# A change to a kernel

A Trainium2 kernel in raw Bass. Each change is traced through the code before it is run; then its result is given, and at the end why.

## The inputs

From the reference program:

~~~python
D_MODEL = 1024
BATCH = 1
SEQ = 512
DEPTH = 1
PLE_DIM = 256
HEAD_DIM = 64
MOBA_HEADS = 8
MOBA_BLOCK = 256
MOBA_TOPK = 3
MOBA_Q_CHUNK = 16
DIFF_HEADS = 4
DIFF_V_DIM = 2 * HEAD_DIM
ROPE_THETA = 500000.0
ROPE_DIM = HEAD_DIM // 4
DENSE_Q_BLOCK = 128
EPS = 1e-6
MOBA_W = MOBA_HEADS * HEAD_DIM
DIFF_QK_W = DIFF_HEADS * 2 * HEAD_DIM
DIFF_W = DIFF_HEADS * DIFF_V_DIM
MIX_W = MOBA_W + DIFF_W
SPLIT_SIZES = (MOBA_W, MOBA_W, MOBA_W, DIFF_QK_W, DIFF_QK_W, DIFF_W, MIX_W)
PROJ_W = sum(SPLIT_SIZES)
kernel_name = "hybrid_moba_diffattn_gated_ple"
_drawn_inputs = setup_inputs
def setup_inputs(seed: int = 0) -> dict:
    key = jax.random.key(seed)
    ks = jax.random.split(key, 14)
    f32 = jnp.float32
    nrm = lambda k, shape, s: jax.random.normal(k, shape, f32) * s
    return {
        "x": nrm(ks[0], (BATCH, SEQ, D_MODEL), 1.0),
        "p": nrm(ks[1], (DEPTH, BATCH, SEQ, PLE_DIM), 1.0),
        "w_in": nrm(ks[2], (DEPTH, D_MODEL, PROJ_W), D_MODEL ** -0.5),
        "w_out": nrm(ks[3], (DEPTH, MIX_W, D_MODEL), MIX_W ** -0.5),
        "g_mix": 1.0 + nrm(ks[4], (DEPTH, D_MODEL), 0.02),
        "diff_lq1": nrm(ks[5], (DEPTH, HEAD_DIM), 0.1),
        "diff_lk1": nrm(ks[6], (DEPTH, HEAD_DIM), 0.1),
        "diff_lq2": nrm(ks[7], (DEPTH, HEAD_DIM), 0.1),
        "diff_lk2": nrm(ks[8], (DEPTH, HEAD_DIM), 0.1),
        "g_subln": 1.0 + nrm(ks[9], (DEPTH, DIFF_V_DIM), 0.02),
        "w_ple": nrm(ks[10], (DEPTH, PLE_DIM, D_MODEL), PLE_DIM ** -0.5),
        "w_ple_gate": nrm(ks[11], (DEPTH, D_MODEL, D_MODEL), D_MODEL ** -0.5),
        "g_ple": 1.0 + nrm(ks[12], (DEPTH, D_MODEL), 0.02),
        "g_final": 1.0 + nrm(ks[13], (D_MODEL,), 0.02),
    }
def setup_inputs(seed=0):
    import zlib
    import numpy as np
    out = dict(_drawn_inputs(seed))
    spreads = {}
    factors = {'g_mix': 4.607,
     'diff_lq1': 200.0,
     'diff_lq2': 3.226,
     'diff_lk2': 4.96,
     'g_subln': 24.585,
     'g_ple': 200.0,
     'g_final': 20.62,
     'p': 3.633,
     'w_ple': 3.626,
     'w_ple_gate': 5.163}
    for name, (base, spread) in spreads.items():
        noise = np.random.default_rng([zlib.crc32(name.encode()), seed]).standard_normal(out[name].shape)
        drawn = base * np.exp(spread * noise) if base else spread * noise
        out[name] = __import__('jax').numpy.asarray(drawn.astype(out[name].dtype))
    for name, factor in factors.items():
        out[name] = (out[name] * factor).astype(out[name].dtype)
    return out
~~~

## The kernel

This version passes the check below. Parts that the changes do not touch are left out, as marked.

~~~python
import numpy as np
import concourse.bass as bass
from concourse import mybir
from concourse.alu_op_type import AluOpType as ALU
from contextlib import ExitStack
D_MODEL, SEQ, PLE_DIM, HEAD_DIM = 1024, 512, 256, 64
MOBA_HEADS, MOBA_BLOCK, MOBA_TOPK, DIFF_HEADS = 8, 256, 3, 4
ROPE_THETA, ROPE_DIM = 500000.0, 16
EPS = 1e-6
LAMBDA_INIT = 0.8 - 0.6 * 1.0
P = 128
assert min(MOBA_TOPK, SEQ // MOBA_BLOCK) == SEQ // MOBA_BLOCK
def build_program(nc, x_t, x, p_t, w_in, w_out, w_gate, w_ple, g_mix, g_ple, g_subln, g_final, lams,
# ... lines 14 to 17 left out
    KT = D_MODEL // P
    ST = SEQ // P
    NU = D_MODEL // P
    MOBA_UNITS = MOBA_HEADS * HEAD_DIM // P
    NH = D_MODEL // SEQ
    HALF = HEAD_DIM
    Q, K, Z, V = range(4)
# ... lines 25 to 29 left out
    SCALE = float(HEAD_DIM) ** -0.5
    T_IN = 0
    T_PLE = T_IN + 4 * NU
    T_P = T_PLE + 2
    T_OUT = T_P + 1
    T_GATE = T_OUT + NH * KT // 2
    T_ALL = T_GATE + NH * KT // 2
    RAW = 4
    ctx = ExitStack()
    with ctx:
        def sb(name, shape, dt=f32):
            return ctx.enter_context(nc.sbuf_tensor(name, shape, dt))
        def sem(name):
            return ctx.enter_context(nc.semaphore(name))
        wsplit = sb("wsplit", [P, 4, 2, 1024], f32r)
# ... lines 45 to 54 stand in the diff
                  wsplit[:, :, :, :].rearrange("p a s c -> p (a s c)")]
        wgate_n = [csplit[:, 0:8192], wsplit[:, :, :, :].rearrange("p a s c -> p (a s c)")]
# ... lines 57 to 63 left out
        raw = sb("raw", [P, RAW, 1024])
        hbuf = sb("hbuf", [P, 4096])
        tbuf = sb("tbuf", [P, 4096])
        xt_raw = hbuf[:, :].rearrange("p (k c) -> p k c", k=KT)
        probs = hbuf[:, 0:2560].rearrange("p (m c) -> p m c", m=2)
        zbuf = hbuf[:, 2560:4096].rearrange("p (b c) -> p b c", b=3)
        h = hbuf[:, :].rearrange("p (s d) -> p s d", s=ST)
        shuf = tbuf[:, 0:1024].rearrange("p (b c) -> p b c", b=2)
        rot = tbuf[:, 1024:2048].rearrange("p (b c) -> p b c", b=2)
        rope_r = tbuf[:, 2048:3072].rearrange("p (b c) -> p b c", b=2)
        rstd = tbuf[:, 3072:3584]
        ztanh = tbuf[:, 3584:4096]
        pe = tbuf[:, :].rearrange("p (s d) -> p s d", s=ST)
# ... lines 77 to 83 stand in the diff
        gm = sb("gm", [P, KT])
        gp = sb("gp", [P, KT])
        gs = sb("gs", [P, 1])
        gs8 = sb("gs8", [P, 1])
        lam_in = sb("lam_in", [P, 4, HEAD_DIM])
        lam_pr = sb("lam_pr", [P, 2, HEAD_DIM])
# ... lines 90 to 96 stand in the diff
        rinv = sb("rinv", [P, ST, 2])
        ssq = sb("ssq", [P, ST, 2])
        ssa = sb("ssa", [P, ST])
        hrs = sb("hrs", [P, ST])
        fsq = sb("fsq", [P, ST, 2])
        fsa = sb("fsa", [P, ST])
        frs = sb("frs", [P, ST])
        def ps(name):
            return ctx.enter_context(nc.psum_tensor(name, [P, 2, SEQ], f32))
        pj, sc, tr, ou = ps("pj"), ps("sc"), ps("tr"), ps("ou")
# ... lines 107 to 137 stand in the diff
            for first, to, stride, n in pt_blocks(step):
                src = tr[:, :, first * P:(first + n) * P].rearrange("p m (b c) -> p m b c", b=n)
                dst = store.rearrange("p m (b c) -> p m b c", c=P)[:, :, to:to + stride * (n - 1) + 1:stride, :]
# ... lines 141 to 152 left out
            return ITEMS.index((kind, n, t))
        block = ctx.enter_context(nc.Block())
        @block.sync
        def _(sp):
            def load_tile(j):
# ... lines 158 to 163 stand in the diff
                    src = w_ple[(j - T_PLE) * P:(j - T_PLE + 1) * P, :]
                elif j < T_OUT:
                    dst, src = halves, p_t.rearrange("(k p) c -> p k c", k=2)
                else:
                    w, t = (w_out, j - T_OUT) if j < T_GATE else (w_gate, j - T_GATE)
                    n, c = divmod(t, KT // 2)
# ... lines 170 to 177 stand in the diff
            for j in range(T_GATE, T_ALL):
                load_tile(j)
            for t in range(ST):
                sp.wait_ge(f_out, t + 1)
                sp.dma_start(out[t * P:(t + 1) * P, :], h[:, t, :]).then_inc(stored, 16)
            sp.wait_ge(stored, 16 * ST)
        @block.tensor
        def _(pe_eng):
# ... lines 186 to 197 stand in the diff
                    mm(o, w_h, usplit[:, 1, kt, :], start=False, stop=False)
                    last = mm(o, w_l, usplit[:, 0, kt, :], start=False, stop=kt == KT - 1)
# ... lines 200 to 206 stand in the diff
                    c = 0
                    for q in STEP_TILES[step]:
# ... lines 209 to 213 left out
                last.then_inc(scores, 1)
# ... lines 215 to 234 left out
            def weigh_values(u):
# ... lines 236 to 240 left out
                for m in range(2 if moba else 1):
                    for kt in range(ST):
# ... lines 243 to 250 left out
                        else:
                            mm(o, vsplit[:, kt, 0:P], ph, start=first, stop=False)
# ... lines 253 to 261 stand in the diff
                    pe_eng.wait_ge(w_lo, T_OUT)
                if g < 2:
                    pe_eng.wait_ge(pj_read, 4 * NU - 1 + g)
                else:
                    pe_eng.wait_ge(pe_read, g - 1)
                o = pj[:, g % 2, :]
# ... lines 268 to 296 left out
                    last.then_inc(item, 1)
            def mix_out(i, kts):
                n = ITEMS[i][1]
                if kts[0] == 0:
                    bank_free(i)
                pe_eng.wait_ge(w_lo, T_OUT + n * KT // 2 + kts[-1] // 2 + 1)
                pe_eng.wait_ge(y_lo, kts[-1] + 1)
                accumulate(i, ysplit, wout_n[n], kts)
            def turn_h(i):
                _, n, t = ITEMS[i]
                bank_free(i)
                pe_eng.wait_ge(h_read, nth(number("out", n, t)))
                for b in range(4):
                    c = n * SEQ + b * P
                    last = nc.tensor.transpose(banks[BANK[i]][:, b * P:(b + 1) * P], h[:, t, c:c + P], ident)
                last.then_inc(item, 1)
            def gate(i):
                _, n, t = ITEMS[i]
                bank_free(i)
                pe_eng.wait_ge(w_lo, T_GATE + (n + 1) * KT // 2)
                pe_eng.wait_ge(ht_lo, nth(number("turn", 1, t)))
                accumulate(i, usplit, wgate_n[n], range(KT))
            for u in range(NU):
# ... lines 320 to 335 stand in the diff
                    weigh_values(u - 2)
                project(u, V)
# ... lines 338 to 342 left out
                if u >= 1:
# ... lines 344 to 349 stand in the diff
            turn_probs(NU - 2, 2)
# ... lines 351 to 359 left out
            mix_out(0, range(0, 2))
# ... lines 361 to 371 stand in the diff
                mix_out(i, range(7, 8))
# ... lines 373 to 379 left out
        @block.scalar
# ... lines 381 to 387 stand in the diff
                    act.wait_ge(item, 1 + number("out", 1, 3))
                elif j >= T_GATE:
                    act.wait_ge(pv, NU)
                elif j >= T_OUT + KT // 2:
                    act.wait_ge(pe_mm, ST * NH)
                elif j >= T_OUT:
                    act.wait_ge(proj, 4 * NU)
                hi = split_target(j)[0]
                if j < T_GATE:
                    A(hi, raw[:, j % RAW, :], ACT.Copy).then_inc(w_hi, 1)
                else:
                    for k in range(2):
                        kt = 2 * ((j - T_GATE) % (KT // 2)) + k
                        last = A(hi[:, k * SEQ:(k + 1) * SEQ], raw[:, j % RAW, k * SEQ:(k + 1) * SEQ], ACT.Copy, scale=gp[:, kt:kt + 1])
                    last.then_inc(w_hi, 1)
            def exponentials(u, step):
                act.wait_ge(maxes, 3 * u + step + 1)
                if u:
                    act.wait_ge(ptrans, 3 * u + step - 2)
                c = 0
                for q in STEP_TILES[step]:
                    n = (q + 1) * P
                    for m in range(2):
                        last = A(probs[:, m, STEP_COL[step] + c:STEP_COL[step] + c + n], sc[:, m, c:c + n], ACT.Exp,
                                 bias=nmax[:, q, m:m + 1], accum_out=rsum[:, q, m:m + 1])
                    c += n
                last.then_inc(exps, 1)
            def probs_hi(u, step):
                act.wait_ge(ptrans, 3 * u + step + 1)
                if step == 0 and u:
                    act.wait_ge(pv, u)
# ... lines 419 to 435 stand in the diff
                    act.wait_ge(pv, u)
                if u < MOBA_UNITS:
                    dst = vsplit[:, :, :].rearrange("p k (m i d) -> p k m i d", m=2, i=2)[:, :, :, 0, :]
                    src = ou[:, 0, :].rearrange("p (k m d) -> p k m d", k=ST, m=2)
                else:
                    dst = vsplit[:, :, 0:P]
                    src = ou[:, 0, :].rearrange("p (k d) -> p k d", k=ST)
                A(dst, src, ACT.Copy).then_inc(v_hi, 1)
            def output_copy(u):
                act.wait_ge(pv, u + 1)
                if u < MOBA_UNITS:
                    if u:
                        act.wait_ge(o_read, u)
                    A(o_tmp[0:HALF, :], ou[HALF:P, 0, :], ACT.Copy)
                    A(o_tmp[HALF:P, :], ou[0:HALF, 1, :], ACT.Copy).then_inc(o_half, 1)
# ... lines 451 to 459 stand in the diff
                    act.wait_ge(z_done, u)
                A(ztanh, zbuf[:, u % 3, :], ACT.Tanh).then_inc(z_tanh, 1)
            def y_round(u):
                act.wait_ge(y_ready, u + 1)
                A(ysplit[:, 0, u, :], o_sb[:, :], ACT.Copy).then_inc(y_hi, 1)
            def embed_read(g):
                t, n = divmod(g, NH)
                act.wait_ge(pe_mm, g + 1)
                if g == 0:
                    act.wait_ge(qk_lo, NU)
                    act.wait_ge(pj_read, 4 * NU)
                A(pe[:, t, n * SEQ:(n + 1) * SEQ], pj[:, g % 2, :], ACT.Copy, scale=0.5).then_inc(pe_read, 1)
            def h_square(k):
                _, n, t = [x for x in ITEMS if x[0] == "out"][k]
# ... lines 474 to 480 stand in the diff
                act.wait_ge(item, i + 1)
                A(usplit[:, 0, 4 * n:4 * n + 4, t * P:(t + 1) * P], banks[BANK[i]].rearrange("p (b c) -> p b c", b=4),
                  ACT.Copy).then_inc(ht_hi, 1)
            def gate_tanh(k):
# ... lines 485 to 492 left out
                A((o_sb, o_tmp)[k % 2][:, :], banks[BANK[i]], ACT.Tanh, scale=hrs[:, t:t + 1]).then_inc(g_tanh, 1)
            def f_square(k):
# ... lines 495 to 503 stand in the diff
            act.dma_start(lam_in[:, :, :], lams.partition_broadcast(P)).then_inc(small_in, 16)
            act.dma_start(gp[:, :], g_ple).then_inc(small_in, 16)
            act.dma_start(gs[:, :], g_subln).then_inc(small_in, 16)
# ... lines 507 to 554 stand in the diff
            y_round(NU - 3)
            embed_read(2)
            weights_hi(T_OUT)
            exponentials(NU - 1, 0)
            embed_read(3)
            probs_hi(NU - 2, 2)
            weights_hi(T_OUT + 1)
            embed_read(4)
            exponentials(NU - 1, 1)
            embed_read(5)
            output_copy(NU - 2)
# ... lines 566 to 572 stand in the diff
            weights_hi(T_OUT + 3)
# ... lines 574 to 580 stand in the diff
                weights_hi(j)
# ... lines 582 to 599 left out
        @block.vector
        def _(dve):
            V_ = nc.vector
            def weights_lo(j):
                dve.wait_ge(w_hi, j + 1)
                hi, lo = split_target(j)
                if j < T_GATE:
                    V_.tensor_tensor(lo, raw[:, j % RAW, :], hi.bitcast(f32), ALU.subtract).then_inc(w_lo, 1)
                else:
                    for k in range(2):
                        kt, c = 2 * ((j - T_GATE) % (KT // 2)) + k, slice(k * SEQ, (k + 1) * SEQ)
                        last = V_.scalar_tensor_tensor(lo[:, c], raw[:, j % RAW, c], gp[:, kt:kt + 1], hi[:, c].bitcast(f32),
                                                       ALU.mult, ALU.subtract)
                    last.then_inc(w_lo, 1)
            def rope_start(u, t):
                n = 2 * u + t
# ... lines 616 to 630 stand in the diff
            def v_scale(u):
# ... lines 632 to 638 stand in the diff
                d = sc[:, :, 0:SEQ].rearrange("p m (b c) -> p m b c", c=P)
                if step == 0:
                    for m in range(2):
                        last = V_.tensor_tensor(d[:, m, 0:3:2, :], d[:, m, 0:3:2, :], mask.unsqueeze(1).broadcast_to([P, 2, P]), ALU.add)
                    last.then_inc(masked, 1)
                else:
                    b = STEP_W[step] // P - 1
                    V_.tensor_tensor(d[:, :, b, :], d[:, :, b, :], mask.unsqueeze(1).broadcast_to([P, 2, P]), ALU.add).then_inc(masked, 1)
                dve.wait_ge(masked, n + 1)
                c = 0
                for q in STEP_TILES[step]:
                    last = V_.tensor_reduce(nmax[:, q, :], sc[:, :, c:c + (q + 1) * P], AX.X, ALU.max, negate=True)
                    c += (q + 1) * P
                last.then_inc(maxes, 1)
# ... lines 653 to 673 left out
            def probs_lo(u, step):
                dve.wait_ge(p_hi, 3 * u + step + 1)
                moba = u < MOBA_UNITS
# ... lines 677 to 692 stand in the diff
                    v = vsplit[:, :, :].rearrange("p k (m i d) -> p k m i d", m=2, i=2)
                    src = ou[:, 0, :].rearrange("p (k m d) -> p k m d", k=ST, m=2)
                    for m in range(2):
                        last = V_.tensor_tensor(v[:, :, m, 1, :], src[:, :, m, :], v[:, :, m, 0, :].bitcast(f32), ALU.subtract)
                    last.then_inc(v_lo, 1)
                else:
                    src = ou[:, 0, :].rearrange("p (k d) -> p k d", k=ST)
                    V_.tensor_tensor(vsplit[:, :, P:2 * P], src, vsplit[:, :, 0:P].bitcast(f32), ALU.subtract).then_inc(v_lo, 1)
            def output_sum(u):
                dve.wait_ge(o_half, u + 1)
                if u:
                    dve.wait_ge(y_lo, u)
                V_.tensor_tensor(o_sb[0:HALF, :], ou[0:HALF, 0, :], o_tmp[0:HALF, :], ALU.add)
# ... lines 706 to 717 stand in the diff
            def residual(k):
# ... lines 719 to 724 left out
                V_.tensor_tensor(h[:, t, c], banks[BANK[i]], h[:, t, c], ALU.add).then_inc(h_read, 1)
            def h_turned_lo(k):
# ... lines 727 to 730 left out
                V_.tensor_tensor(usplit[:, 1, a[1], a[2]], banks[BANK[i]].rearrange("p (b c) -> p b c", b=4),
                                 usplit[:, 0, a[1], a[2]].bitcast(f32), ALU.subtract).then_inc(ht_lo, 1)
            def gate_add(k):
# ... lines 734 to 736 left out
                V_.scalar_tensor_tensor(g, g, 1.0, pe[:, t, c], ALU.add, ALU.mult).then_inc(g_mul, 1)
                dve.wait_ge(g_mul, k + 1)
                V_.tensor_tensor(h[:, t, c], h[:, t, c], g, ALU.add).then_inc(g_add, 1)
# ... lines 740 to 769 stand in the diff
            last.then_inc(tab_done, 1)
            dve.wait_ge(tab_done, 1)
            def inverses(u, step):
                reciprocals(u, step)
# ... lines 774 to 796 stand in the diff
                    maxima(u - 1, 1)
# ... lines 798 to 804 stand in the diff
                    probs_lo(u - 1, 0)
                    values_lo(u - 1)
# ... lines 807 to 815 stand in the diff
            maxima(NU - 1, 0)
            inverses(NU - 1, 0)
            probs_lo(NU - 2, 2)
            weights_lo(T_OUT + 1)
            maxima(NU - 1, 1)
            inverses(NU - 1, 1)
            maxima(NU - 1, 2)
            probs_lo(NU - 1, 0)
            inverses(NU - 1, 2)
# ... lines 825 to 834 stand in the diff
            for j in range(T_OUT + 6, T_GATE):
# ... lines 836 to 856 left out
        def _(pool):
            G = nc.gpsimd
            own = [0]
            def link(ins):
                own[0] += 1
                ins.then_inc(pool_own, 1)
                pool.wait_ge(pool_own, own[0])
# ... lines 864 to 868 left out
            def normalise(u, step):
                n = 3 * u + step
                moba = u < MOBA_UNITS
                pool.wait_ge(recips, n + 1 if moba else 2 * n + 2 - STEPS * MOBA_UNITS)
                c = STEP_COL[step]
                for q in STEP_TILES[step]:
                    w = slice(c, c + (q + 1) * P)
                    for m in (0, 1) if moba else (1,):
                        last = G.tensor_scalar(probs[:, m, w], probs[:, m, w], rinv[:, q, m:m + 1], 1.0, ALU.mult, ALU.mult)
                    c += (q + 1) * P
                last.then_inc(probs_ready if moba else weighted, 1)
# ... lines 880 to 886 left out
            def inverse_rms(to, a, b, tmp, done, half):
                link(G.tensor_tensor(tmp, a, b, ALU.add))
                link(G.tensor_scalar(tmp, tmp, 1.0 / D_MODEL, EPS, ALU.mult, ALU.add))
                if half:
                    link(G.tensor_tensor(tmp, tmp, mhalf[:, 0:tmp.shape[1]], ALU.pow))
                    G.tensor_scalar(to, tmp, 0.5, 1.0, ALU.mult, ALU.mult).then_inc(done, 1)
                else:
                    G.tensor_tensor(to, tmp, mhalf[:, 0:tmp.shape[1]], ALU.pow).then_inc(done, 1)
            for kt in range(1, KT, 2):
                pool.wait_ge(u_lo, kt + 1)
# ... lines 897 to 909 stand in the diff
                    normalise(u - 1, 1)
                if u - 2 >= MOBA_UNITS:
# ... lines 912 to 917 stand in the diff
            for t in range(ST):
                pool.wait_ge(f_sq, ST + t + 1)
                inverse_rms(frs[:, t:t + 1], fsq[:, t, 0:1], fsq[:, t, 1:2], fsa[:, t:t + 1], f_rstd, False)
def kernel(**inputs):
# ... lines 922 to 930 left out
    w_in = np.stack([w[:, :, c:c + P] for c in starts])
    w_in = w_in.reshape(units, 4, D_MODEL // P, P, P).transpose(0, 3, 1, 2, 4)
# ... lines 933 to 955 left out
~~~

## The check

Each version is built for the chip and then run in the instruction-level simulator with its race detector on. The run must end, and the outputs must be finite and agree with the reference within bounds. A version can fail by a data race, a semaphore race, a deadlock, NaN or inf, wrong values, a read of memory that it has not written, or a refusal by the build. The simulator fills memory that was never written with NaN and refuses most reads of bytes that still belong to an earlier tile. The race detector takes semaphore waits and drains, with what follows from them, as order. Queue order serves between TensorE's matmuls and transposes, except in the row-tile case below; on another engine it does not order a compute instruction's write after an earlier compute instruction's read, whatever the distance. It also counts as data races, when nothing orders them, two engines on one PSUM bank and 32-partition quadrant, reads included; two matmuls from different row tiles of one tiling mode into one bank and quadrant; and two Pool instructions in which different Q7 cores both read or both write the same 16 partitions, the cores being counted from each operand's start partition. A wait on an engine's compute instruction covers its earlier compute instructions. Most reads of SBUF or PSUM bytes last written under another tensor's name are refused, padding included.

## Change 1, to the kernel above

~~~diff
--- before.py
+++ after.py
@@ -45,10 +45,12 @@
         usplit = sb("usplit", [P, 2, KT, SEQ], f32r)
         csplit = sb("csplit", [P, 9216], f32r)
         ysplit = sb("ysplit", [P, 2, NU, SEQ], f32r)
+        qksplit = sb("qksplit", [P, 2, 2, SEQ], f32r)
         vsplit = sb("vsplit", [P, ST, 2 * P], f32r)
         pt_hi = csplit[:, 0:3072].rearrange("p (m c) -> p m c", m=2)
         pt_lo = csplit[:, 3072:6144].rearrange("p (m c) -> p m c", m=2)
         qs = csplit[:, 6144:7168].rearrange("p (m c) -> p m c", m=2)
+        kst = csplit[:, 7168:9216].rearrange("p (i m c) -> p i m c", i=2, m=2)
         k_hi = csplit[:, 7168:8192].rearrange("p (m c) -> p m c", m=2)
         k_lo = csplit[:, 8192:9216].rearrange("p (m c) -> p m c", m=2)
         wout_n = [usplit[:, :, :, :].rearrange("p s k c -> p (s k c)"),
@@ -77,7 +79,7 @@
         v_t = sb("v_t", [P, SEQ])
         o_sb = sb("o_sb", [P, SEQ])
         o_tmp = sb("o_tmp", [P, SEQ])
-        sq = sb("sq", [P, 2, SEQ])
+        xsum = sb("xsum", [P, SEQ])
         gfin = sb("gfin", [P, D_MODEL])
         cst = sb("cst", [P, 3 * P])
         ident, mask, ones = cst[:, 0:P], cst[:, P:2 * P], cst[:, 2 * P:3 * P]
@@ -90,7 +92,7 @@
         lam_s = sb("lam_s", [P, 2])
         lam_e = sb("lam_e", [P, 2])
         nlam = sb("nlam", [P, 1])
-        eps = sb("eps", [P, 1])
+        rms4 = sb("rms4", [P, ST])
         mhalf = sb("mhalf", [P, ST])
         nmax = sb("nmax", [P, ST, 2])
         rsum = sb("rsum", [P, ST, 2])
@@ -107,31 +109,32 @@
         banks = [pj[:, 0, :], pj[:, 1, :], sc[:, 0, :], sc[:, 1, :],
                  tr[:, 0, :], tr[:, 1, :], ou[:, 0, :], ou[:, 1, :]]
         raw_in = [sem(f"raw_in{i}") for i in range(RAW)]
+        w0_in = [sem(f"w0_in{i}") for i in range(4)]
         xt_in = [sem(f"xt_in{k}") for k in range(KT)]
         x_in = [sem(f"x_in{t}") for t in range(ST)]
-        gm_in, small_in, cst_in, rope_in, stored = [sem(n) for n in "gm_in small_in cst_in rope_in stored".split()]
-        u_hi, u_lo, x_sq, x_sum, x_ms, x_std, x_rstd, tab_done = [
-            sem(n) for n in "u_hi u_lo x_sq x_sum x_ms x_std x_rstd tab_done".split()]
-        lam_prod, lam_sum, lam_exp, lam_done, gs_done, set_done = [
-            sem(n) for n in "lam_prod lam_sum lam_exp lam_done gs_done set_done".split()]
-        w_hi, w_lo, proj, pj_read, turned, roped, qk_hi, qk_lo = [
-            sem(n) for n in "w_hi w_lo proj pj_read turned roped qk_hi qk_lo".split()]
+        gm_in, w0_hi, w0_lo, small_in, cst_in, rope_in, stored = [sem(n) for n in "gm_in w0_hi w0_lo small_in cst_in rope_in stored".split()]
+        u_hi, u_lo, x_sq, x_sum, x_ms, x_mean, x_rstd, x_wide, x_bc, rstd_done, tab_done = [
+            sem(n) for n in "u_hi u_lo x_sq x_sum x_ms x_mean x_rstd x_wide x_bc rstd_done tab_done".split()]
+        lam_prod, lam_sum, lam_exp, lam_done, gs_done = [
+            sem(n) for n in "lam_prod lam_sum lam_exp lam_done gs_done".split()]
+        w_hi, w_lo, proj, pj_read, turned, roped, qk_hi, qk_lo, stacked = [
+            sem(n) for n in "w_hi w_lo proj pj_read turned roped qk_hi qk_lo stacked".split()]
         scores, masked, maxes, exps, recips, weighted, probs_ready, ptrans, p_hi, p_lo = [
             sem(n) for n in "scores masked maxes exps recips weighted probs_ready ptrans p_hi p_lo".split()]
-        vtrans, v_hi, v_lo, pv, o_half, o_read, o_sq, o_ms, o_std, o_inv, o_norm = [
-            sem(n) for n in "vtrans v_hi v_lo pv o_half o_read o_sq o_ms o_std o_inv o_norm".split()]
+        vtrans, v_hi, v_lo, pv, o_half, o_read, o_sq, o_ms, o_mean, o_rstd, o_wide, o_bc = [
+            sem(n) for n in "vtrans v_hi v_lo pv o_half o_read o_sq o_ms o_mean o_rstd o_wide o_bc".split()]
         z_tanh, z_done, y_ready, y_hi, y_lo = [sem(n) for n in "z_tanh z_done y_ready y_hi y_lo".split()]
         pe_mm, pe_read, item, h_read, h_sq, h_rstd, ht_hi, ht_lo = [
             sem(n) for n in "pe_mm pe_read item h_read h_sq h_rstd ht_hi ht_lo".split()]
         g_tanh, g_mul, g_add, f_sq, f_rstd, f_out, pool_own = [
             sem(n) for n in "g_tanh g_mul g_add f_sq f_rstd f_out pool_own".split()]
+        def pj_bank(j):
+            return sc[:, j - 2, :] if j in (Z, V) else pj[:, j % 2, :]
         def split_target(j):
             if j < T_OUT:
                 return wsplit[:, j % 4, 0, :], wsplit[:, j % 4, 1, :]
             t, region = (j - T_OUT, wout_n) if j < T_GATE else (j - T_GATE, wgate_n)
             return chunk(region[t // (KT // 2)], t % (KT // 2))
-        def raw_ready(eng, j):
-            eng.wait_ge(raw_in[j % RAW], 16 * (j // RAW + 1))
         def pt_blocks(step):
             return [[(0, 0, 1, 2), (2, 5, 1, 1)], [(0, 2, 4, 3)], [(0, 3, 4, 3), (3, 8, 1, 1)]][step]
         def pt_views(store, step):
@@ -158,6 +161,13 @@
                 if j >= RAW:
                     sp.wait_ge(w_lo, j - RAW + 1)
                 dst, halves = raw[:, j % RAW, :], raw[:, j % RAW, :].rearrange("p (k c) -> p k c", k=2)
+                if j == 0:
+                    for c in range(4):
+                        w = slice(256 * c, 256 * c + 256)
+                        sp.dma_start(dst[:, w], w_in[0, :, 0, w]).then_inc(w0_in[c], 16)
+                        k = 2 * c + 1
+                        sp.dma_start(xt_raw[:, k, :], x_t[k * P:(k + 1) * P, :]).then_inc(xt_in[k], 16)
+                    return
                 if j < T_PLE:
                     src = w_in[j // 4, :, j % 4, :]
                 elif j < T_P:
@@ -170,8 +180,20 @@
                     dst = halves
                     src = w[2 * c * P:(2 * c + 2) * P, n * SEQ:(n + 1) * SEQ].rearrange("(k p) c -> p k c", k=2)
                 sp.dma_start(dst, src).then_inc(raw_in[j % RAW], 16)
+            def stack_qk(u):
+                sp.wait_ge(qk_lo, 2 * u + 2)
+                if u:
+                    sp.wait_ge(scores, 3 * u)
+                for m in range(2):
+                    a = slice(m * HALF, (m + 1) * HALF)
+                    for i in range(2):
+                        to = slice(i * HALF, (i + 1) * HALF)
+                        sp.dma_start(qs[to, m, :], qksplit[a, 0, i, :]).then_inc(stacked, 16)
+                        sp.dma_start(kst[to, :, m, :], qksplit[a, 1, :, :]).then_inc(stacked, 16)
             for j in range(T_GATE):
                 load_tile(j)
+                if j % 4 == 1 and 2 <= j // 4 <= NU + 1:
+                    stack_qk(j // 4 - 2)
             sp.wait_ge(y_ready, NU)
             for t in range(ST):
                 sp.dma_start(h[:, t, :], x[t * P:(t + 1) * P, :]).then_inc(x_in[t], 16)
@@ -186,12 +208,14 @@
             mm = nc.tensor.matmul
             def project(u, t):
                 j = 4 * u + t
-                pe_eng.wait_ge(w_lo, j + 1)
-                if j >= 2:
-                    pe_eng.wait_ge(pj_read, j - 1)
-                o = pj[:, j % 2, :]
+                if j:
+                    pe_eng.wait_ge(w_lo, j + 1)
+                if j >= 4:
+                    pe_eng.wait_ge(pj_read, max(j - 1, 4) if j > 5 else j - 3)
+                o = pj_bank(j)
                 for kt in range(KT):
                     if j == 0:
+                        pe_eng.wait_ge(w0_lo, kt // 2 + 1)
                         pe_eng.wait_ge(u_lo, kt + 1)
                     w_h, w_l = (wsplit[:, j % 4, i, kt * P:(kt + 1) * P] for i in range(2))
                     mm(o, w_h, usplit[:, 0, kt, :], start=kt == 0, stop=False)
@@ -200,7 +224,9 @@
                 last.then_inc(proj, 1)
             def score(u, step):
                 if step == 0:
-                    pe_eng.wait_ge(qk_lo, u + 1)
+                    pe_eng.wait_ge(stacked, 128 * (u + 1))
+                    if u == 0:
+                        pe_eng.wait_ge(pj_read, 4)
                 if 3 * u + step:
                     pe_eng.wait_ge(exps, 3 * u + step)
                 for m in range(2):
@@ -253,9 +279,21 @@
                             mm(o, vsplit[:, kt, 0:P], pl, start=False, stop=False)
                             last = mm(o, vsplit[:, kt, P:2 * P], ph, start=False, stop=end)
                 last.then_inc(pv, 1)
+            def sums_by_token(src, done):
+                for t in range(ST):
+                    last = mm(ou[:, 1, t:t + 1], src[:, t * P:(t + 1) * P], ones[:, 0:1], start=t == 0, stop=t == ST - 1,
+                              skip_group_check=True)
+                last.then_inc(done, 1)
+            def to_all_partitions(src, done):
+                for t in range(ST):
+                    last = mm(ou[:, 1, t * P:(t + 1) * P], src[:, t * P:(t + 1) * P], ident, start=True, stop=True)
+                last.then_inc(done, 1)
             def square_sum(u):
                 pe_eng.wait_ge(o_sq, u - MOBA_UNITS + 1)
-                mm(ou[:, 1, :], ones, o_tmp[:, :], start=True, stop=True).then_inc(o_ms, 1)
+                sums_by_token(o_tmp, o_ms)
+            def spread_rms(u):
+                pe_eng.wait_ge(o_wide, u - MOBA_UNITS + 1)
+                to_all_partitions(o_tmp, o_bc)
             def embed(g):
                 t, n = divmod(g, NH)
                 if g == 0:
@@ -320,16 +358,21 @@
                 project(u, Q)
                 if u >= 2:
                     turn_probs(u - 2, 1)
+                if u - 3 >= MOBA_UNITS:
+                    spread_rms(u - 3)
                 project(u, K)
                 if u == 0:
                     pe_eng.wait_ge(cst_in, 16)
                     pe_eng.wait_ge(x_sum, KT - 1)
-                    mm(ou[:, 1, :], ones, sq[:, 0, :], start=True, stop=True).then_inc(x_ms, 1)
+                    sums_by_token(xsum, x_ms)
                 if u >= 2:
                     turn_probs(u - 2, 2)
                 if u >= 1:
                     score(u - 1, 0)
                 project(u, Z)
+                if u == 0:
+                    pe_eng.wait_ge(x_wide, 1)
+                    to_all_partitions(xsum, x_bc)
                 if u >= 1:
                     score(u - 1, 1)
                 if u >= 2:
@@ -344,6 +387,7 @@
                     turn_values(u - 1)
             embed(0), embed(1)
             turn_probs(NU - 2, 1)
+            spread_rms(NU - 3)
             embed(2)
             score(NU - 1, 0)
             embed(3)
@@ -361,11 +405,13 @@
             turn_probs(NU - 1, 1)
             mix_out(0, range(2, 6))
             turn_probs(NU - 1, 2)
+            spread_rms(NU - 2)
             mix_out(1, range(0, 6))
             weigh_values(NU - 1)
             mix_out(2, range(0, 6))
             square_sum(NU - 1)
             mix_out(3, range(0, 6))
+            spread_rms(NU - 1)
             for i in range(4):
                 mix_out(i, range(6, 7))
             for i in range(4):
@@ -381,7 +427,7 @@
         def _(act):
             A = nc.scalar.activation
             def weights_hi(j):
-                raw_ready(act, j)
+                act.wait_ge(raw_in[j % RAW], 16 * (j // RAW + (j % RAW > 0)))
                 if 4 <= j < T_OUT:
                     act.wait_ge(proj, j - 3)
                 elif j >= T_GATE + KT // 2:
@@ -419,17 +465,11 @@
                 for src, dst in per_map(pt_views(pt_hi, step), u < MOBA_UNITS):
                     last = A(dst, src, ACT.Copy)
                 last.then_inc(p_hi, 1)
-            def qk_stack_hi(u):
-                act.wait_ge(roped, 2 * u + 1)
+            def qk_hi_of(u, t):
+                act.wait_ge(roped, 2 * u + t + 1)
                 if u:
-                    act.wait_ge(scores, 3 * u)
-                A(qs[0:HALF, 0, :], rot[0:HALF, 0, :], ACT.Copy, scale=SCALE)
-                A(qs[HALF:P, 1, :], rot[HALF:P, 0, :], ACT.Copy, scale=SCALE)
-                act.wait_ge(roped, 2 * u + 2)
-                for m in range(2):
-                    for half in range(2):
-                        last = A(k_hi[half * HALF:(half + 1) * HALF, m, :], rot[m * HALF:(m + 1) * HALF, 1, :], ACT.Copy)
-                last.then_inc(qk_hi, 1)
+                    act.wait_ge(stacked, 128 * u)
+                A(qksplit[:, t, 0, :], rot[:, t, :], ACT.Copy, scale=(SCALE, 1.0)[t]).then_inc(qk_hi, 1)
             def values_hi(u):
                 act.wait_ge(vtrans, u + 1)
                 if u:
@@ -451,9 +491,9 @@
                 else:
                     act.wait_ge(y_lo, u)
                     A(o_sb[:, :], ou[:, 0, :], ACT.Copy).then_inc(o_half, 1)
-            def output_std(u):
+            def output_mean(u):
                 act.wait_ge(o_ms, u - MOBA_UNITS + 1)
-                A(o_tmp[:, :], ou[:, 1, :], ACT.Sqrt, bias=eps[:, 0:1], scale=1.0 / P).then_inc(o_std, 1)
+                A(rms4[:, :], ou[:, 1, 0:ST], ACT.Copy, scale=1.0 / P).then_inc(o_mean, 1)
             def z_gate(u):
                 act.wait_ge(pj_read, 4 * u + Z + 1)
                 if u:
@@ -474,7 +514,7 @@
                 act.wait_ge(h_read, k + 1)
                 if k:
                     act.wait_ge(h_sq, k)
-                A(sq[:, 1, :], h[:, t, n * SEQ:(n + 1) * SEQ], ACT.Square, accum_out=ssq[:, t, n:n + 1]).then_inc(h_sq, 1)
+                A(v_t[:, :], h[:, t, n * SEQ:(n + 1) * SEQ], ACT.Square, accum_out=ssq[:, t, n:n + 1]).then_inc(h_sq, 1)
             def h_turned_hi(k):
                 i = [x for x in range(len(ITEMS)) if ITEMS[x][0] == "turn"][k]
                 _, n, t = ITEMS[i]
@@ -495,9 +535,9 @@
                 _, n, t = [x for x in ITEMS if x[0] == "gate"][k]
                 act.wait_ge(g_add, k + 1)
                 act.wait_ge(f_sq, k) if k else act.wait_ge(h_sq, ST * NH)
-                A(sq[:, 1, :], h[:, t, n * SEQ:(n + 1) * SEQ], ACT.Square, accum_out=fsq[:, t, n:n + 1]).then_inc(f_sq, 1)
+                A(v_t[:, :], h[:, t, n * SEQ:(n + 1) * SEQ], ACT.Square, accum_out=fsq[:, t, n:n + 1]).then_inc(f_sq, 1)
             act.dma_start(gm[:, :], g_mix).then_inc(gm_in, 16)
-            for kt in range(KT):
+            for kt in range(0, KT, 2):
                 act.dma_start(xt_raw[:, kt, :], x_t[kt * P:(kt + 1) * P, :]).then_inc(xt_in[kt], 16)
             act.dma_start(cst[:, :], consts).then_inc(cst_in, 16)
             act.dma_start(rope_r, rope.rearrange("b p c -> p b c")).then_inc(rope_in, 16)
@@ -507,48 +547,49 @@
             act.dma_start(gfin[:, :], g_final.partition_broadcast(P)).then_inc(small_in, 16)
             act.wait_ge(gm_in, 16)
             for kt in range(KT):
+                if kt % 2 == 0:
+                    w = slice(128 * kt, 128 * kt + 256)
+                    act.wait_ge(w0_in[kt // 2], 16)
+                    A(wsplit[:, 0, 0, w], raw[:, 0, w], ACT.Copy).then_inc(w0_hi, 1)
                 act.wait_ge(xt_in[kt], 16)
                 A(usplit[:, 0, kt, :], xt_raw[:, kt, :], ACT.Copy, scale=gm[:, kt:kt + 1]).then_inc(u_hi, 1)
-                if kt == 2:
-                    weights_hi(0)
-                if kt % 2 == 1 and kt > 1:
-                    act.wait_ge(u_lo, kt - 2)
-                    A(xt_raw[:, kt - 3, :], xt_raw[:, kt - 3, :], ACT.Square).then_inc(x_sq, 1)
             weights_hi(1)
-            for kt in (KT - 2,):
+            for kt in range(0, KT, 2):
                 act.wait_ge(u_lo, kt + 1)
                 A(xt_raw[:, kt, :], xt_raw[:, kt, :], ACT.Square).then_inc(x_sq, 1)
             weights_hi(2)
             act.wait_ge(x_ms, 1)
-            act.wait_ge(set_done, 1)
-            A(rstd, ou[:, 1, :], ACT.Sqrt, bias=eps[:, 0:1], scale=1.0 / D_MODEL).then_inc(x_std, 1)
+            A(rms4[:, :], ou[:, 1, 0:ST], ACT.Copy, scale=1.0 / D_MODEL).then_inc(x_mean, 1)
             act.wait_ge(lam_sum, 1)
             A(lam_e[:, :], lam_s[:, :], ACT.Exp).then_inc(lam_exp, 1)
+            act.wait_ge(x_bc, 1)
+            A(rstd, ou[:, 1, :], ACT.Copy).then_inc(rstd_done, 1)
             for u in range(NU):
                 if u >= 2:
                     probs_hi(u - 2, 1)
                 weights_hi(4 * u + 3)
+                if u >= 2:
+                    probs_hi(u - 2, 2)
+                if u >= 1:
+                    exponentials(u - 1, 0)
+                qk_hi_of(u, Q)
                 if u >= 3:
                     y_round(u - 3)
-                if u >= 2:
-                    probs_hi(u - 2, 2)
-                if u >= 1:
-                    exponentials(u - 1, 0)
                 weights_hi(4 * u + 4)
                 if u >= 1:
                     exponentials(u - 1, 1)
                 if u >= 2:
                     output_copy(u - 2)
                 z_gate(u)
+                qk_hi_of(u, K)
                 weights_hi(4 * u + 5)
                 if u >= 1:
                     exponentials(u - 1, 2)
                     probs_hi(u - 1, 0)
                 if u - 2 >= MOBA_UNITS:
-                    output_std(u - 2)
+                    output_mean(u - 2)
                 if u >= 1:
                     values_hi(u - 1)
-                qk_stack_hi(u)
                 weights_hi(4 * u + 6)
             embed_read(0), embed_read(1)
             probs_hi(NU - 2, 1)
@@ -566,7 +607,7 @@
             exponentials(NU - 1, 2)
             probs_hi(NU - 1, 0)
             embed_read(6), embed_read(7)
-            output_std(NU - 2)
+            output_mean(NU - 2)
             values_hi(NU - 1)
             weights_hi(T_OUT + 2)
             probs_hi(NU - 1, 1)
@@ -574,7 +615,7 @@
             y_round(NU - 2)
             probs_hi(NU - 1, 2)
             output_copy(NU - 1)
-            output_std(NU - 1)
+            output_mean(NU - 1)
             weights_hi(T_OUT + 4), weights_hi(T_OUT + 5)
             y_round(NU - 1)
             for j in range(T_OUT + 6, T_GATE + KT // 2):
@@ -616,15 +657,15 @@
                 dve.wait_ge(proj, 4 * u + t + 1)
                 if u:
                     dve.wait_ge(roped, n - 1)
-                    dve.wait_ge(qk_lo, u)
-                o = pj[:, (4 * u + t) % 2, :]
+                    dve.wait_ge(qk_lo, n - 1)
+                o = pj_bank(4 * u + t)
                 V_.stream_shuffle(shuf[:, t, :], o, [*range(8, 16), *range(8), *range(16, 32)])
                 V_.tensor_tensor(rot[:, t, :], o, rope_r[:, 0, :], ALU.mult).then_inc(pj_read, 1)
             def z_scale(u):
                 dve.wait_ge(proj, 4 * u + Z + 1)
                 if u >= 3:
                     dve.wait_ge(y_ready, u - 2)
-                V_.scalar_tensor_tensor(zbuf[:, u % 3, :], pj[:, (4 * u + Z) % 2, :], 0.5, rstd, ALU.mult, ALU.mult).then_inc(pj_read, 1)
+                V_.scalar_tensor_tensor(zbuf[:, u % 3, :], pj_bank(4 * u + Z), 0.5, rstd, ALU.mult, ALU.mult).then_inc(pj_read, 1)
             def z_silu(u):
                 dve.wait_ge(z_tanh, u + 1)
                 V_.scalar_tensor_tensor(zbuf[:, u % 3, :], ztanh, 1.0, zbuf[:, u % 3, :], ALU.add, ALU.mult).then_inc(z_done, 1)
@@ -632,7 +673,7 @@
                 dve.wait_ge(proj, 4 * u + V + 1)
                 if u:
                     dve.wait_ge(vtrans, u)
-                V_.tensor_tensor(v_t[:, :], pj[:, (4 * u + V) % 2, :], rstd, ALU.mult).then_inc(pj_read, 1)
+                V_.tensor_tensor(v_t[:, :], pj_bank(4 * u + V), rstd, ALU.mult).then_inc(pj_read, 1)
             def maxima(u, step):
                 n = 3 * u + step
                 dve.wait_ge(scores, n + 1)
@@ -677,16 +718,10 @@
                 for (src, dst), (_, hi) in zip(per_map(pt_views(pt_lo, step), moba), per_map(pt_views(pt_hi, step), moba)):
                     last = V_.tensor_tensor(dst, src, hi.bitcast(f32), ALU.subtract)
                 last.then_inc(p_lo, 1)
-            def qk_stack_lo(u):
-                dve.wait_ge(qk_hi, u + 1)
-                q, k = rot[:, 0, :], rot[:, 1, :]
-                V_.scalar_tensor_tensor(qs[HALF:P, 0, :], q[0:HALF], SCALE, qs[0:HALF, 0, :].bitcast(f32), ALU.mult, ALU.subtract)
-                V_.scalar_tensor_tensor(qs[0:HALF, 1, :], q[HALF:P], SCALE, qs[HALF:P, 1, :].bitcast(f32), ALU.mult, ALU.subtract)
-                for m in range(2):
-                    a = slice(m * HALF, (m + 1) * HALF)
-                    for half in range(2):
-                        last = V_.tensor_tensor(k_lo[half * HALF:(half + 1) * HALF, m, :], k[a], k_hi[a, m, :].bitcast(f32), ALU.subtract)
-                last.then_inc(qk_lo, 1)
+            def qk_lo_of(u, t):
+                dve.wait_ge(qk_hi, 2 * u + t + 1)
+                V_.scalar_tensor_tensor(qksplit[:, t, 1, :], rot[:, t, :], (SCALE, 1.0)[t], qksplit[:, t, 0, :].bitcast(f32),
+                                        ALU.mult, ALU.subtract).then_inc(qk_lo, 1)
             def values_lo(u):
                 dve.wait_ge(v_hi, u + 1)
                 if u < MOBA_UNITS:
@@ -706,12 +741,14 @@
                 V_.tensor_tensor(o_sb[HALF:P, :], ou[HALF:P, 1, :], o_tmp[HALF:P, :], ALU.add).then_inc(o_read, 1)
             def output_norm(u):
                 k = u - MOBA_UNITS
-                dve.wait_ge(o_std, k + 1)
-                V_.reciprocal(o_tmp[:, :], o_tmp[:, :]).then_inc(o_inv, 1)
-                dve.wait_ge(o_inv, k + 1)
+                dve.wait_ge(o_bc, k + 1)
                 if k == 0:
                     dve.wait_ge(gs_done, 1)
-                V_.scalar_tensor_tensor(o_sb[:, :], o_sb[:, :], gs8[:, 0:1], o_tmp[:, :], ALU.mult, ALU.mult).then_inc(o_read, 1)
+                V_.scalar_tensor_tensor(o_sb[:, :], o_sb[:, :], gs8[:, 0:1], ou[:, 1, :], ALU.mult, ALU.mult).then_inc(o_read, 1)
+            def widen_rms(u):
+                dve.wait_ge(o_rstd, u - MOBA_UNITS + 1)
+                V_.tensor_copy(o_tmp[:, :].rearrange("p (t c) -> p t c", t=ST),
+                               rms4[:, :].unsqueeze(2).broadcast_to([P, ST, P])).then_inc(o_wide, 1)
             def y_rest(u):
                 dve.wait_ge(y_hi, u + 1)
                 V_.tensor_tensor(ysplit[:, 1, u, :], o_sb[:, :], ysplit[:, 0, u, :].bitcast(f32), ALU.subtract).then_inc(y_lo, 1)
@@ -740,30 +777,36 @@
             def final_scale(t):
                 dve.wait_ge(f_rstd, t + 1)
                 V_.scalar_tensor_tensor(h[:, t, :], h[:, t, :], frs[:, t:t + 1], gfin[:, :], ALU.mult, ALU.mult).then_inc(f_out, 1)
-            V_.memset(eps[:, :], EPS).then_inc(set_done, 1)
             for kt in range(KT):
+                if kt % 2 == 0:
+                    w = slice(128 * kt, 128 * kt + 256)
+                    dve.wait_ge(w0_hi, kt // 2 + 1)
+                    V_.tensor_tensor(wsplit[:, 0, 1, w], raw[:, 0, w], wsplit[:, 0, 0, w].bitcast(f32), ALU.subtract).then_inc(w0_lo, 1)
                 dve.wait_ge(u_hi, kt + 1)
                 V_.scalar_tensor_tensor(usplit[:, 1, kt, :], xt_raw[:, kt, :], gm[:, kt:kt + 1], usplit[:, 0, kt, :].bitcast(f32),
                                         ALU.mult, ALU.subtract).then_inc(u_lo, 1)
-                if kt == 3:
-                    weights_lo(0)
+            dve.wait_ge(w0_lo, 4)
+            dve.sem_inc(w_lo, 1)
             weights_lo(1)
             for kt in range(1, KT):
                 dve.wait_ge(x_sq, kt // 2 + 1)
                 dve.wait_ge(pool_own, (kt + 1) // 2)
                 if kt > 1:
                     dve.wait_ge(x_sum, kt - 1)
-                a = xt_raw[:, 0, :] if kt == 1 else sq[:, 0, :]
-                V_.tensor_tensor(sq[:, 0, :], a, xt_raw[:, kt, :], ALU.add).then_inc(x_sum, 1)
+                a = xt_raw[:, 0, :] if kt == 1 else xsum[:, :]
+                V_.tensor_tensor(xsum[:, :], a, xt_raw[:, kt, :], ALU.add).then_inc(x_sum, 1)
             weights_lo(2)
             dve.wait_ge(small_in, 64)
             V_.tensor_tensor(lam_pr[:, :, :], lam_in[:, 0:3:2, :], lam_in[:, 1:4:2, :], ALU.mult).then_inc(lam_prod, 1)
             dve.wait_ge(lam_prod, 1)
             V_.tensor_reduce(lam_s[:, :], lam_pr[:, :, :], AX.X, ALU.add).then_inc(lam_sum, 1)
             V_.tensor_scalar(gs8[:, :], gs[:, :], 1.0 - LAMBDA_INIT, None, ALU.mult).then_inc(gs_done, 1)
-            dve.wait_ge(x_std, 1)
-            V_.reciprocal(rstd, rstd).then_inc(x_rstd, 1)
             dve.wait_ge(x_rstd, 1)
+            V_.tensor_copy(xsum[:, :].rearrange("p (t c) -> p t c", t=ST),
+                           rms4[:, :].unsqueeze(2).broadcast_to([P, ST, P])).then_inc(x_wide, 1)
+            dve.wait_ge(lam_exp, 1)
+            V_.tensor_scalar(nlam[:, :], lam_e[:, 1:2], lam_e[:, 0:1], LAMBDA_INIT, ALU.subtract, ALU.subtract).then_inc(lam_done, 1)
+            dve.wait_ge(rstd_done, 1)
             dve.wait_ge(rope_in, 16)
             for i in range(2):
                 last = V_.tensor_tensor(rope_r[:, i, :], rope_r[:, i, :], rstd, ALU.mult)
@@ -774,23 +817,22 @@
                 if u >= MOBA_UNITS:
                     combine(u, step)
             for u in range(NU):
-                rope_start(u, Q)
                 if u >= 2:
                     probs_lo(u - 2, 1)
+                if u - 3 >= MOBA_UNITS:
+                    widen_rms(u - 3)
+                rope_start(u, Q)
                 weights_lo(4 * u + 3)
+                rope_start(u, K)
+                if u >= 1:
+                    maxima(u - 1, 0)
+                if u >= 2:
+                    probs_lo(u - 2, 2)
+                if u >= 1:
+                    inverses(u - 1, 0)
                 if u - 3 >= MOBA_UNITS:
                     output_norm(u - 3)
-                rope_start(u, K)
-                if u >= 2:
-                    probs_lo(u - 2, 2)
-                if u >= 1:
-                    maxima(u - 1, 0)
-                    inverses(u - 1, 0)
-                if u >= 3:
-                    y_rest(u - 3)
-                if u == 0:
-                    dve.wait_ge(lam_exp, 1)
-                    V_.tensor_scalar(nlam[:, :], lam_e[:, 1:2], lam_e[:, 0:1], LAMBDA_INIT, ALU.subtract, ALU.subtract).then_inc(lam_done, 1)
+                qk_lo_of(u, Q)
                 weights_lo(4 * u + 4)
                 z_scale(u)
                 if u >= 1:
@@ -798,7 +840,10 @@
                     inverses(u - 1, 1)
                 if 0 <= u - 2 < MOBA_UNITS:
                     output_sum(u - 2)
+                if u >= 3:
+                    y_rest(u - 3)
                 z_silu(u)
+                qk_lo_of(u, K)
                 weights_lo(4 * u + 5)
                 if u >= 1:
                     maxima(u - 1, 2)
@@ -807,9 +852,9 @@
                 v_scale(u)
                 if u >= 1:
                     inverses(u - 1, 2)
-                qk_stack_lo(u)
                 weights_lo(4 * u + 6)
             probs_lo(NU - 2, 1)
+            widen_rms(NU - 3)
             output_norm(NU - 3)
             y_rest(NU - 3)
             weights_lo(T_OUT)
@@ -825,10 +870,12 @@
             values_lo(NU - 1)
             weights_lo(T_OUT + 2)
             probs_lo(NU - 1, 1)
+            widen_rms(NU - 2)
             weights_lo(T_OUT + 3)
+            probs_lo(NU - 1, 2)
             output_norm(NU - 2)
-            probs_lo(NU - 1, 2)
             y_rest(NU - 2)
+            widen_rms(NU - 1)
             output_norm(NU - 1)
             weights_lo(T_OUT + 4), weights_lo(T_OUT + 5)
             y_rest(NU - 1)
@@ -897,13 +944,20 @@
                 own[0] += 1
                 G.tensor_tensor(xt_raw[:, kt, :], xt_raw[:, kt, :], xt_raw[:, kt, :], ALU.mult).then_inc(pool_own, 1)
             link(G.memset(mhalf[:, :], -0.5))
+            def token_rms(mean_done, count, done):
+                pool.wait_ge(mean_done, count)
+                link(G.tensor_scalar(rms4[:, :], rms4[:, :], 1.0, EPS, ALU.mult, ALU.add))
+                G.tensor_tensor(rms4[:, :], rms4[:, :], mhalf[:, :], ALU.pow).then_inc(done, 1)
+            token_rms(x_mean, 1, x_rstd)
             for u in range(NU + 2):
+                if u - 3 >= MOBA_UNITS:
+                    token_rms(o_mean, u - 3 - MOBA_UNITS + 1, o_rstd)
                 if u < NU:
                     rope_finish(u, Q)
+                if 1 <= u <= NU:
+                    normalise(u - 1, 0)
                 if u >= 3:
                     gate_output(u - 3)
-                if 1 <= u <= NU:
-                    normalise(u - 1, 0)
                 if u < NU:
                     rope_finish(u, K)
                 if 1 <= u <= NU:
@@ -912,6 +966,7 @@
                     output_square(u - 2)
                 if 1 <= u <= NU:
                     normalise(u - 1, 2)
+            token_rms(o_mean, NU - MOBA_UNITS, o_rstd)
             gate_output(NU - 1)
             pool.wait_ge(h_sq, ST * NH)
             inverse_rms(hrs[:, :], ssq[:, :, 0], ssq[:, :, 1], ssa[:, :], h_rstd, True)
~~~

### Trace

1. The hunks in order.
   - Buffers: `qksplit` and `kst` are added (`kst` views columns 7168:9216 of `csplit`). `sq` becomes `xsum`, and `eps` becomes `rms4` [P, 4].
   - Semaphores: `w0_in[0..3]`, `w0_hi`, `w0_lo`, `stacked`, `x_mean`, `x_wide`, `x_bc`, `rstd_done`, `o_mean`, `o_rstd`, `o_wide`, `o_bc` are added. `raw_ready`, `set_done`, `x_std`, `o_std`, `o_inv`, `o_norm` go.
   - `pj_bank`: Z and V projections move to `sc` banks 0 and 1.
   - SP: tile 0 arrives in four 256-column pieces with the odd x_t tiles. `stack_qk` copies q and k by DMA.
   - PE: `project` waits change, score waits on `stacked`, and token sums and a spread use `ou` bank 1.
   - ACT: the raw wait count, `qk_hi_of`, `output_mean`, squares into `v_t`, a new prologue, and a new order per unit.
   - DVE: `qk_lo_of`, `widen_rms`, `output_norm` reading PSUM, a new prologue with `sem_inc(w_lo, 1)`, and a new order.
   - Pool: `token_rms`, with `normalise(u-1, 0)` ahead of `gate_output`.

2. Raw tile counts. ACT waits `16 * (j // RAW + (j % RAW > 0))`. Tile 0 no longer increments `raw_in[0]`, so j=4 needs 16 and j=8 needs 32, while j=1 and j=5 on slot 1 need 16 and 32. SP's `return` for j=0 skips the increment, and the numbers match. Slot 0 is overwritten by j=4 after `w_lo` >= 1, which DVE gives after `w0_lo` >= 4, so the pieces have been read. This closes.

3. First projection. PE waits `w0_lo` >= kt//2+1 and `u_lo` >= kt+1. DVE increments `w0_lo` once per even kt and `u_lo` once per kt. Piece kt//2 covers columns 256*(kt//2) onward, which are exactly stationary blocks kt and kt+1. ACT wrote the high parts before `w0_hi`, and DVE waited on it. This closes.

4. Square sum. ACT squares even tiles after `u_lo` >= kt+1, giving `x_sq` 1 to 4. Pool squares odd tiles, giving `pool_own` 1 to 4. DVE at kt=1 wants 1 and 1, at kt=4 wants `x_sq` 3 and `pool_own` 2, and at kt=7 wants 4 and 4. `x_sum` reaches 7, the `KT - 1` that PE awaits. This closes.

5. Statistic layout. `sums_by_token` gives out[m, t] = sum over partitions of src[k, 128t+m]. The first write has start, which clears the bank's bits, and the other three columns then overwrite, as the Trainium skill's PSUM page states for clear bits. `to_all_partitions` gives out[m, n] = rms4[n, t], the wanted broadcast. Values are sound here. `output_norm` takes one tensor from PSUM, which that page allows.

6. Is the count of `w_hi` still what `weights_lo` expects? The printed, unchanged line is `dve.wait_ge(w_hi, j + 1)`. The only increments of `w_hi` are in `weights_hi`: `A(hi, raw[:, j % RAW, :], ACT.Copy).then_inc(w_hi, 1)` and the gate form. Before the change `weights_hi(0)` ran inside the kt loop and made the count j+1 after tile j. It is now removed, and its replacement is `A(wsplit[:, 0, 0, w], raw[:, 0, w], ACT.Copy).then_inc(w0_hi, 1)`, another semaphore. DVE repairs its own side with `dve.sem_inc(w_lo, 1)`, but no matching increment of `w_hi` appears in the ACT prologue, which the document prints whole. After `weights_hi(j)`, `w_hi` is therefore j.

7. Does the off-by-one merely delay DVE? Values by hand:
   - ACT after its kt loop: `w_hi` = 0. `weights_hi(1)` makes it 1.
   - DVE after its kt loop: `w0_lo` = 4, `w_lo` = 1, then `weights_lo(1)` waits `w_hi` >= 2.
   - ACT goes on: its four squares need only `u_lo` up to 7, which DVE has already given. `weights_hi(2)` needs `raw_in[2]` >= 16, which SP's load of tile 2 gives. `w_hi` = 2.
   - DVE passes `weights_lo(1)`, so `w_lo` = 2. It adds the squares, so `x_sum` = 7, and reaches `weights_lo(2)`, which waits `w_hi` >= 3.

8. Who gives `w_hi` = 3? Only `weights_hi(3)`, the first weight call of the u=0 loop. Before it ACT has, in order, `act.wait_ge(x_ms, 1)`, the `rms4` copy, `act.wait_ge(lam_sum, 1)`, the Exp, `act.wait_ge(x_bc, 1)`, and the `rstd` copy. PE can project K with `w_lo` >= 2 and then form the sums, so `x_ms` arrives and `x_mean` follows. ACT then stands at `lam_sum` >= 1.

9. Who gives `lam_sum`? DVE's `V_.tensor_reduce(lam_s[:, :], lam_pr[:, :, :], AX.X, ALU.add).then_inc(lam_sum, 1)`, placed after `weights_lo(2)`. DVE is stopped at `w_hi` >= 3 with value 2, and ACT is stopped at `lam_sum` >= 1 with value 0. The two wait on each other. Pool can finish `token_rms` and raise `x_rstd`, but DVE's wait for it lies further on. PE stops at `project(0, Z)`, wanting `w_lo` >= 3. SP can load tile 4 once `w_lo` >= 1 and tile 5 at 2, then stops at tile 6. None of these touches `w_hi`.

10. Could an omitted line raise `w_hi`? The omitted end of the ACT block, and the omitted Pool helpers, follow or lie outside the printed prologues, and the passing code's count j+1 left no spare increment. The old count confirms it: tiles 0, 1 and 2 gave 3 there, so `weights_lo(2)` passed.

11. Remaining places, briefly. `stacked` rises by 8 DMAs of 16, which is 128 per unit, and matches the waits. `o_sq` for unit k follows `o_sb`, whose write waits `y_lo`, hence the preceding `output_norm`, so `ou` bank 1 is not overwritten early. `token_rms` counts run 1, 2, 3 at u = 7, 8, 9 and then 4. The tail's bank assignments are left out, and execution does not get there.

12. Weighing. The cycle ACT (`lam_sum`) against DVE (`w_hi` >= 3) is met on every schedule in the prologue, before any unit's attention work. No unordered access was found in the part that runs before it. The forecast is a deadlock.

Verdict before the run: it deadlocks (chance of passing: 3 in 100).

### Result

The version was refused by the build.

~~~text
ValueError: only gpsimd can initiate dmas that cast (dtypes that differ, or float32r to float32r), but attempted to cast in_=AP(tensor=SBTensorHandle(name='qksplit', shape=VecI64([128, 2, 2, 512]), dtype=dt.float32r, base_partition=0, manual_sbuf_range=None, manual_base_name=None, donated_from=None), offset=0, ap=[[2048, 64], [1, 512]], const_val=None, runtime_checks=(), dep_tracking_offset=None) to out=AP(tensor=SBTensorHandle(name='csplit', shape=VecI64([128, 9216]), dtype=dt.float32r, base_partition=0, manual_sbuf_range=None, manual_base_name=None, donated_from=None), offset=6144, ap=[[9216, 64], [1, 512]], const_val=None, runtime_checks=(), dep_tracking_offset=None)
  line 1008, in kernel: build_program(nc, *args, out)
  line 158, in build_program: @block.sync
  line 196, in _: stack_qk(j // 4 - 2)
  line 191, in stack_qk: sp.dma_start(qs[to, m, :], qksplit[a, 0, i, :]).then_inc(stacked, 16)
~~~

## Trying a fix

The build refuses `stack_qk`'s DMA: `qksplit` and `csplit` are both float32r, which counts as a cast, and only gpsimd may cast. The `kst` copy is alike. A repair must move raw bytes; viewing both sides as f32 keeps SP's queue and waits.

Four deadlocks lie behind it. As steps 6 to 9 found, `w_hi` lacks tile 0's increment, so `weights_lo(j)` must wait for j. `output_sum(1)` waits `y_lo` >= 1 before DVE's own `y_rest(0)`. At u = 8 Pool's `normalise(7, 0)` precedes `gate_output(5)`, while ACT's `y_round(5)` precedes `exponentials(7, 0)`. DVE's `probs_lo(7, 2)` now precedes `output_norm(6)`, while ACT's `y_round(6)` precedes `probs_hi(7, 2)`. Each needs one reordering.

~~~diff
--- before.py
+++ after.py
@@ -189,6 +189,6 @@
                     for i in range(2):
                         to = slice(i * HALF, (i + 1) * HALF)
-                        sp.dma_start(qs[to, m, :], qksplit[a, 0, i, :]).then_inc(stacked, 16)
-                        sp.dma_start(kst[to, :, m, :], qksplit[a, 1, :, :]).then_inc(stacked, 16)
+                        sp.dma_start(qs[to, m, :].bitcast(f32), qksplit[a, 0, i, :].bitcast(f32)).then_inc(stacked, 16)
+                        sp.dma_start(kst[to, :, m, :].bitcast(f32), qksplit[a, 1, :, :].bitcast(f32)).then_inc(stacked, 16)
             for j in range(T_GATE):
                 load_tile(j)
@@ -613,6 +613,6 @@
             probs_hi(NU - 1, 1)
             weights_hi(T_OUT + 3)
+            probs_hi(NU - 1, 2)
             y_round(NU - 2)
-            probs_hi(NU - 1, 2)
             output_copy(NU - 1)
             output_mean(NU - 1)
@@ -643,5 +643,5 @@
             V_ = nc.vector
             def weights_lo(j):
-                dve.wait_ge(w_hi, j + 1)
+                dve.wait_ge(w_hi, j)
                 hi, lo = split_target(j)
                 if j < T_GATE:
@@ -839,8 +839,8 @@
                     maxima(u - 1, 1)
                     inverses(u - 1, 1)
+                if u >= 3:
+                    y_rest(u - 3)
                 if 0 <= u - 2 < MOBA_UNITS:
                     output_sum(u - 2)
-                if u >= 3:
-                    y_rest(u - 3)
                 z_silu(u)
                 qk_lo_of(u, K)
@@ -955,7 +955,9 @@
                 if u < NU:
                     rope_finish(u, Q)
+                if u == NU:
+                    gate_output(u - 3)
                 if 1 <= u <= NU:
                     normalise(u - 1, 0)
-                if u >= 3:
+                if u >= 3 and u != NU:
                     gate_output(u - 3)
                 if u < NU:
~~~

With f32 on both sides the DMA copies already rounded bytes, and the 128 increments per unit stay. `w_hi` is j after tile j, and the reordered waits each have an earlier giver. The main risks are a build rule on float32r matmul operands last written by a plain f32 DMA, the untested `sem_inc` and `skip_group_check`, and a wait in left-out lines. The printed counts close, so a pass is somewhat more likely than not. Chance of passing: 60 in 100.

The patched version passed the check.

The run confirms that the patched version builds and passes; it was not run on a chip. The bitcast cures the fault for the check. No run tested the other hunks alone, so the four deadlocks are read from the code and were not shown by a run. "A repair must move raw bytes" is too strict, since the message also allows a cast on a DMA that gpsimd issues. Nor must `weights_lo(j)` wait for j: an increment of `w_hi` for tile 0 would also close that count. "Each needs one reordering" is false of `w_hi`, which gets a new count. The two cycles through `gate_output` rest on its left-out body, a guess. Pool's new order is given up at u = 8. `qk_lo` now rises twice per unit, so `act.wait_ge(qk_lo, NU)` covers only units 0 to 3; `2 * NU` would keep its old meaning.

## Why change 1 failed

The Trainium skill's DMA page gives the rule: a float32r source is read as float32, so a float32r destination always casts, and a cast is allowed only on a DMA issued from GpSimd. Before the change no DMA filled these operands: ACT and DVE wrote `qs`, `k_hi` and `k_lo` themselves, and the rule does not touch engine writes. No conversion was wanted, since `qksplit` already held the split values.

On a chip. The build refuses this version, so no program exists and nothing reaches a chip.

The trace in hindsight. The forecast of step 12 is false, since the build refused the version. The omission lies in step 11: its count for `stacked` is right, but the operands' dtype was never set against the issuing engine. The declarations with `f32r` and the block `@block.sync` were both printed.

The deadlock of steps 6 to 10 recounts correctly from the printed lines, but the build stopped first, and a refusal ranks before any hang. In the patched version `weights_lo` waits `w_hi` >= j, so that cycle is gone.

The trace also passed over the new order on DVE. `output_sum(1)` waits `y_lo` >= 1, and the only `y_rest` call that can give it stood after it on the same engine.

Step 1 misread `pj_bank`: its test `j in (Z, V)` holds only for j = 2 and 3, so only unit 0's Z and V projections move to `sc`. It also lists `raw_ready`, a helper function, among the semaphores. Neither error bore on the result.

To carry over. When a change adds a DMA, check the dtype on both sides against the issuing engine before counting semaphores: dtypes that differ, or a float32r destination, make it a cast, allowed from gpsimd only. A copy of raw bytes is no cast when both sides are viewed as one dtype other than float32r, such as float32.
